# A change to a kernel

A Trainium2 kernel in Tile for eight cores. Each change is traced through the code before it is run; then its result is given, and at the end why.

## The inputs

From the reference program:

~~~python
D_MODEL = 1024
BATCH = 1
SEQ = 256
DEPTH = 2
GRID_W = 64
CTX_LEN = 256
N_HEADS = 16
N_KV_HEADS = 4
HEAD_DIM = 64
GROUP = N_HEADS // N_KV_HEADS
ROPE_THETA = 10000.0
ROPE_PAIRS_PER_AXIS = HEAD_DIM // 4
Q_BLOCK = 128
D_CONV = D_MODEL
CONV_K = 31
CONV_PAD = (CONV_K - 1) // 2
D_FF = 2816
N_EXPERTS = 8
TOP_K = 2
D_EXPERT = 3584
MOE_BLOCK = 128
N_BRANCHES = 2
N_MOD = 6
EPS = 1e-6
Q_W = N_HEADS * HEAD_DIM
KV_W = N_KV_HEADS * HEAD_DIM
OFF_K = Q_W
OFF_V = OFF_K + KV_W
OFF_CONV = OFF_V + KV_W
OFF_GATE = OFF_CONV + 2 * D_CONV
IN_W = OFF_GATE + N_BRANCHES * D_MODEL
N_DENSE = (DEPTH + 1) // 2
N_MOE = DEPTH // 2
kernel_name = "hybrid_gqa_conformer_moe_dit"
_drawn_inputs = setup_float32
def setup_float32(seed: int = 0) -> dict:
    key = jax.random.key(0)
    ks = iter(jax.random.split(key, 40))
    def nrm(shape, scale):
        return jax.random.normal(next(ks), shape, jnp.float32) * scale
    def gain(shape):
        return 1.0 + nrm(shape, 0.02)
    D = D_MODEL
    return {
        "x": nrm((BATCH, SEQ, D), 1.0),
        "c": nrm((BATCH, D), 1.0),
        "ctx": nrm((BATCH, CTX_LEN, D), 1.0),
        "c_ctx": nrm((D,), 1.0),
        "w_ada": nrm((DEPTH, D, N_MOD * D), D ** -0.5),
        "b_ada": nrm((DEPTH, N_MOD * D), 0.02),
        "g_mix": gain((DEPTH, D)),
        "g_ffn": gain((DEPTH, D)),
        "w_in": nrm((DEPTH, D, IN_W), D ** -0.5),
        "q_norm": gain((DEPTH, HEAD_DIM)),
        "k_norm": gain((DEPTH, HEAD_DIM)),
        "w_attn_o": nrm((DEPTH, Q_W, D), Q_W ** -0.5),
        "conv_dw": nrm((DEPTH, CONV_K, D_CONV), CONV_K ** -0.5),
        "conv_b": nrm((DEPTH, D_CONV), 0.02),
        "conv_ln_g": gain((DEPTH, D_CONV)),
        "conv_ln_b": nrm((DEPTH, D_CONV), 0.02),
        "w_conv_o": nrm((DEPTH, D_CONV, D), D_CONV ** -0.5),
        "w_out": nrm((DEPTH, D, D), D ** -0.5),
        "w_ff_gate": nrm((N_DENSE, D, D_FF), D ** -0.5),
        "w_ff_up": nrm((N_DENSE, D, D_FF), D ** -0.5),
        "w_ff_down": nrm((N_DENSE, D_FF, D), D_FF ** -0.5),
        "w_router": nrm((N_MOE, D, N_EXPERTS), D ** -0.5),
        "b_router": nrm((N_MOE, N_EXPERTS), 0.01),
        "w_moe_gate": nrm((N_MOE, N_EXPERTS, D, D_EXPERT), D ** -0.5),
        "w_moe_up": nrm((N_MOE, N_EXPERTS, D, D_EXPERT), D ** -0.5),
        "w_moe_down": nrm((N_MOE, N_EXPERTS, D_EXPERT, D), D_EXPERT ** -0.5),
        "g_final": gain((D,)),
    }
def setup_float32(seed=0):
    import zlib
    import numpy as np
    out = dict(_drawn_inputs(seed))
    spreads = {}
    factors = {'q_norm': 8.0,
     'k_norm': 8.0,
     'conv_b': 6.684,
     'conv_ln_g': 2.709,
     'conv_ln_b': 3.606,
     'g_final': 7.786,
     'b_router': 3.212}
    for name, (base, spread) in spreads.items():
        noise = np.random.default_rng([zlib.crc32(name.encode()), seed]).standard_normal(out[name].shape)
        drawn = base * np.exp(spread * noise) if base else spread * noise
        out[name] = __import__('jax').numpy.asarray(drawn.astype(out[name].dtype))
    for name, factor in factors.items():
        out[name] = (out[name] * factor).astype(out[name].dtype)
    return out
def setup_inputs():
    return {k: jnp.asarray(v).astype(jnp.bfloat16) for k, v in setup_float32(0).items()}
~~~

## The kernel

This version passes the check below. Parts that the changes do not touch are left out, as marked.

~~~python
import numpy as np
import ml_dtypes
import concourse.bass as bass
import concourse.tile as tile
from concourse import mybir
F32 = mybir.dt.float32
F16 = mybir.dt.float16
B16 = mybir.dt.bfloat16
I32 = mybir.dt.int32
A = mybir.ActivationFunctionType
OP = mybir.AluOpType
AX = mybir.AxisListType
ENG = mybir.EngineType
ALL8 = ("core_a", "core_b", "hbm")
EPS = 1e-6
BIG = 11264
def input_shard_spec():
    return {
# ... lines 19 to 27 left out
        "w_ff_gate": (None, None, ALL8),
        "w_ff_up": (None, None, ALL8),
        "w_ff_down": (None, ALL8, None),
        "w_router": (None, ALL8, None),
        "w_moe_gate": (None, None, None, ALL8),
        "w_moe_up": (None, None, None, ALL8),
        "w_moe_down": (None, None, ALL8, None),
# ... lines 35 to 61 left out
def kernel(tc, ins, outs):
    nc = tc.nc
    V, S, T, G = nc.vector, nc.scalar, nc.tensor, nc.gpsimd
    pid = nc.partition_id()
    kvh = pid // 2
    grp = [list(range(8))]
    WAIT = mybir.DependencyInfo(mybir.DependencyClass.Sync, mybir.DependencyReason.SCHED_ONLY)
    with (
        tc.sbuf_pool(name="cst", bufs=1) as cp,
        tc.sbuf_pool(name="ex", bufs=1) as ep,
        tc.sbuf_pool(name="big", bufs=6) as bp,
        tc.sbuf_pool(name="act", bufs=1) as ap,
    ):
        pctx = tc.psum_pool(name="ps", bufs=1)
        pcur = [pctx.__enter__(), 6]
        def mmt(shape=(128, 512), name="mm"):
            return pcur[0].tile(list(shape), F32, name=name, tag="mm", bufs=pcur[1])
        def smt(shape, name="sm"):
            return pcur[0].tile(list(shape), F32, name=name, tag="sm", bufs=2)
        gate = {"after": None}
        def wdma(out, in_):
            d = nc.sync.dma_start(out=out, in_=in_)
# ... lines 84 to 89 stand in the diff
        s0 = s0ctx.__enter__()
        tf_np, tb_np, io_np = _tables()
        bA, bB, bC, bF, bM0, bM1 = [big(n) for n in ("bA", "bB", "bC", "bF", "M0", "M1")]
        crow = cp.tile([16, 128], B16, name="crow")
        xf = s0.tile([128, 4, 1024], B16, name="xf")
        xo = s0.tile([128, 4, 128], B16, name="xo")
        tb = cp.tile([128, tb_np.shape[1]], B16, name="tb")
        nc.sync.dma_start(out=xf[:, 0:2, :], in_=ins["x"][0].rearrange("(i p) f -> p i f", p=128))
        nc.scalar.dma_start(out=crow[0:8, :], in_=ins["c"][0, :].rearrange("(k f) -> k f", f=128))
        nc.scalar.dma_start(out=crow[8:16, :], in_=ins["c_ctx"][:].rearrange("(k f) -> k f", f=128))
        nc.scalar.dma_start(out=tb[:], in_=nc.inline_tensor(tb_np, name="tb_c")[:, :])
        nc.sync.dma_start(out=xf[:, 2:4, :], in_=ins["ctx"][0].rearrange("(i p) f -> p i f", p=128))
        adc = bC[:, 0:2048].rearrange("p (k j f) -> p k j f", k=8, j=2)
        wad = ins["w_ada"][0].rearrange("(k p) (j f) -> p k j f", p=128, f=1024)
        for j in (1, 0):
            nc.sync.dma_start(out=adc[:, :, j, :], in_=wad[:, :, j, bass.ds(pid * 128, 128)])
        nc.scalar.dma_start(out=xo[:, 0:2, :], in_=ins["x"][0][:, bass.ds(pid * 128, 128)].rearrange("(i p) f -> p i f", p=128))
        nc.scalar.dma_start(out=xo[:, 2:4, :], in_=ins["ctx"][0][:, bass.ds(pid * 128, 128)].rearrange("(i p) f -> p i f", p=128))
        WIN = ((0, 1536, 128), (128, 2560, 128), (256, 0, 128), (448, 1024, 64), (512, 1280, 64), (576, 3584, 128), (704, 4608, 128))
        def load_win(l, b, parts):
            t = b[:, 0:6656].rearrange("p (k f) -> p k f", k=8)
# ... lines 111 to 124 stand in the diff
            nc.scalar.dma_start(out=rows[16 + 6 * l:22 + 6 * l, :],
                                in_=ins["b_ada"][l].rearrange("(j f) -> j f", f=1024)[:, bass.ds(pid * 128, 128)])
        for nm, r in (("g_mix", 28), ("g_ffn", 30), ("conv_b", 32), ("conv_ln_g", 34), ("conv_ln_b", 36)):
            nc.gpsimd.dma_start(out=rows[r:r + 2, :], in_=ins[nm][:, :])
        for nm, r in (("q_norm", 39), ("k_norm", 41)):
            for hh in range(2):
                nc.gpsimd.dma_start(out=rows[r:r + 2, hh * 64:hh * 64 + 64], in_=ins[nm][:, :])
        nc.scalar.dma_start(out=rows[43:105, :], in_=ins["conv_dw"].rearrange("l k f -> (l k) f"))
        tf = cp.tile([128, tf_np.shape[1]], F32, name="tf")
# ... lines 134 to 138 left out
        hs16 = cp.tile([128, 2], F16, name="hs16")
        V.tensor_copy(hs16[:], tb[:, 640:642])
        id16 = cp.tile([128, 128], F16, name="id16")
        V.tensor_copy(id16[:], idb)
        one16 = cp.tile([128, 1], F16, name="one16")
        V.memset(one16[:], 1.0)
        oneb = cp.tile([128, 1], B16, name="oneb")
        V.memset(oneb[:], 1.0)
        epst = cp.tile([128, 2], F32, name="epst")
        V.memset(epst[:, 0:1], EPS)
# ... lines 149 to 154 stand in the diff
        c_ps = smt([128, 16])
        T.matmul(c_ps[:], crow[:], tb[0:16, 0:16], start=True, stop=True)
        cth = cp.tile([128, 16], F32, name="cth")
        S.activation(cth[:], c_ps[:], A.Tanh, scale=0.5)
        V.tensor_scalar(cth[:], cth[:], 0.5, 0.5, OP.mult, OP.add)
        V.tensor_tensor(cth[:], cth[:], c_ps[:], OP.mult)
        cs = cp.tile([128, 8, 4], F16, name="cs")
        ctv = cth[:].rearrange("p (v k) -> p k v", v=2)
        V.tensor_copy(cs[:, :, 0:2], ctv)
        V.tensor_tensor(cs[:, :, 2:4], ctv, cs[:, :, 0:2], OP.subtract)
        def warm(n):
            w = smt([128, 512], name="warm")
            for _ in range(n):
                T.matmul(w[:], idb, tb[:, 0:512], start=True, stop=True)
        def colls(bufs, n):
            return tc.collective(replica_groups=grp, shared_outs=[b[:] for b in bufs], sems=n)
        def ag(cc, sem, dst, src):
            inc = cc.remote_dma_broadcast_einops(dst, src, remote_sem=sem, repeat="R p f -> S p R f")
            cc.wait_inc(sem, inc, acquire=[dst])
        def a2a(cc, sem, dst, src):
            inc = cc.remote_dma_broadcast_einops(dst, src, remote_sem=sem, rearrange="R p S f -> S p R f")
            cc.wait_inc(sem, inc, acquire=[dst])
        def vec(r, l=0):
            return vt[:, r + l:r + l + 1]
        mod = [cp.tile([128, 6, 2], F32, name=f"mod{l}") for l in range(2)]
        modx = [cp.tile([128, 6, 2], F32, name=f"modx{l}") for l in range(2)]
        def mod_scale(l, js):
            for j in js:
                if j in (1, 4):
                    V.tensor_scalar(modx[l][:, j, :], mod[l][:, j, :], 1.0, vec(28 if j == 1 else 30, l), OP.add, OP.mult)
                elif j in (2, 5):
                    V.tensor_scalar(modx[l][:, j, :], mod[l][:, j, :], 0.5, None, OP.mult)
        EA = ep.tile([128, 8, 512], F16, name="EA")
        EB = ep.tile([128, 8, 512], F16, name="EB")
        EC = ep.tile([128, 8, 512], F16, name="EC")
        mr0 = ep.tile([128, 8, 20], F32, name="mr0")
        sb0 = ep.tile([128, 8, 8], F32, name="sb0")
        sb1 = ep.tile([128, 8, 4], F32, name="sb1")
        sb2 = ep.tile([128, 8, 4], F32, name="sb2")
        sc0 = ep.tile([128, 8, 4], F32, name="sc0")
        sc1 = ep.tile([128, 8, 26], F32, name="sc1")
        EAf = EA[:].rearrange("p r f -> p (r f)")
        EBf = EB[:].rearrange("p r f -> p (r f)")
        X = ap.tile([128, 512], F32, name="X")
        h_own = ap.tile([128, 512], F16, name="h_own")
        def split2(pool, r32, shape, nm):
            hi = pool.tile(list(shape), B16, name=f"sh{nm}")
            lo = pool.tile(list(shape), B16, name=f"sl{nm}")
            V.tensor_copy(hi[:], r32)
            V.tensor_tensor(lo[:], r32, hi[:], OP.subtract)
            return hi, lo
        def token_bcast(out_ps, hl, ntile):
            for i in range(ntile):
                for j, t in enumerate(hl):
                    T.matmul(out_ps[:, i * 128:(i + 1) * 128], t[:, i:i + 1].to_broadcast([128, 128]), idb, start=j == 0, stop=j == 1)
        def norm_own(pool, cc, sem, dst, Xsrc, a, sh, out16, nm):
            sq = pool.tile([128, 512], B16, name=f"sq{nm}")
            S.activation(sq[:], Xsrc, A.Square)
            ps = smt([128, 4])
            for i in range(4):
                T.matmul(ps[:, i:i + 1], sq[:, i * 128:(i + 1) * 128], oneb[:], start=True, stop=True)
            st = pool.tile([128, 4], F32, name=f"st{nm}")
            V.tensor_copy(st[:, 0:4], ps[:])
            ag(cc, sem, dst[:], st[:])
# ... lines 219 to 225 stand in the diff
            rb = mmt()
            token_bcast(rb, hl, 4)
            for v in range(2):
                sl = slice(v * 256, (v + 1) * 256)
                tmp = pool.tile([128, 256], F32, name=f"nt{nm}{v}")
                V.scalar_tensor_tensor(tmp[:], Xsrc[:, sl], a[:, v:v + 1], rb[:, sl], OP.mult, OP.mult)
                S.activation(out16[:, sl], tmp[:], A.Identity, bias=sh[:, v:v + 1])
            warm_act(A.Tanh, out16[0:1, 0:1])
        def make_diag(l, b):
            d = b[:, 6144:6144 + 31 * 128].rearrange("p (k f) -> p k f", k=31)
            for k in range(31):
                eng = G if k % 3 == 2 else V
                eng.tensor_scalar(d[:, k, :], idb, vec(43 + 31 * l + k), 0.5, OP.mult, OP.mult)
            return d
        def mix(l, pool, cc, sems, win, prj, hall, hlo, zall, oall, mall, statb, modx, diag, hook):
            nq = 4 if l == 0 else 2
            nt = nq * 128
            nseg = nq // 2
            fine = hlo is not None
            wc, wo, wu = prj
            def proj(o, n=nt, lo=False):
                ps = mmt((128, n))
                srcs = [hall, hlo] if lo else [hall]
                for s_, src in enumerate(srcs):
                    for k in range(8):
                        i = T.matmul(ps[:], win[:, k, o:o + 128], src[:, k, 0:n],
                                     start=s_ == 0 and k == 0, stop=s_ == len(srcs) - 1 and k == 7)
                return ps, i
            zp = pool.tile([128, nseg, 286], F16, name=f"zp{l}")
# ... lines 255 to 265 left out
            for which in range(2):
                rg = pool.tile([128, 128], B16, name=f"rg{l}{which}")
                V.tensor_scalar(rg[:], rotb, vec(39 if which == 0 else 41, l), None, OP.mult)
                rgs.append(rg)
# ... lines 270 to 272 left out
            ga, gi = proj(0)
            hook("inproj", gi)
            gg, _ = proj(128)
            tg = pool.tile([128, nt], F32, name=f"tg{l}")
            S.activation(tg[:], gg[:], A.Tanh, scale=0.5)
            V.scalar_tensor_tensor(zp[:, :, 15:271], tg[:].rearrange("p (s t) -> p s t", s=nseg), 1.0,
                                   ga[:].rearrange("p (s t) -> p s t", s=nseg), OP.add, OP.mult)
            G.tensor_copy(win[:, :, 384:448], win[:, :, 448:512])
            sq2 = [pool.tile([128, nt], F16, name=f"qs{l}", tag="q1"), pool.tile([128, 512], F16, name=f"ks{l}", tag="k1")]
            raw, t1s = [], []
            for which in range(2):
                nn = nq if which == 0 else 4
                ps, _ = proj(256, lo=fine) if which == 0 else proj(384, 512, lo=fine)
# ... lines 286 to 301 left out
            for k in range(31):
                T.matmul(cv[:], diag[:, k, :], zp[:, :, k:k + 256], start=k == 0, stop=k == 30)
                if k == 9:
                    st_ps = smt([128, 4, 4])
                    for i in range(4):
                        if i < nq:
                            T.matmul(st_ps[:, i, 0:2], sq2[0][:, i * 128:(i + 1) * 128], hs16[:], start=True, stop=True)
                        T.matmul(st_ps[:, i, 2:4], sq2[1][:, i * 128:(i + 1) * 128], hs16[:], start=True, stop=True)
                    S.activation(rs[:, 0:nq, 0:2], st_ps[:, 0:nq, 0:2], A.Sqrt, scale=64.0, bias=eps64)
                    S.activation(rs[:, :, 2:4], st_ps[:, :, 2:4], A.Sqrt, bias=eps1)
                    V.reciprocal(rs[:], rs[:])
                    rhl = split2(pool, rs[:], [128, 4, 4], f"rs{l}")
                    for which in range(2):
                        ro = mmt((128, 256))
# ... lines 316 to 320 left out
                        G.tensor_tensor(t1s[which][:, 0:256], t1s[which][:, 0:256], t2[:], OP.add)
                if k == 17:
                    for which in (1, 0):
                        nn = nq if which == 0 else 4
                        rb = mmt((128, nn * 128))
# ... lines 326 to 336 left out
                        if fine:
                            l16 = pool.tile([128, nn * 128], F16, name=f"l16{l}{which}")
                            (G if which else V).tensor_tensor(l16[:], t1[:], h16[:], OP.subtract)
                        hl[which] = (h16, l16)
            (qh, ql), (kh, kl) = hl[0], hl[1]
            zc = pool.tile([128, nt], F16, name=f"zc{l}")
            S.activation(zc[:], cv[:], A.Identity, bias=vec(32, l))
            zq = pool.tile([128, nt], B16, name=f"zq{l}")
            V.tensor_tensor(zq[:], zc[:], zc[:], OP.mult)
            v_ps = mmt((128, 4, 64))
            for i in range(4):
                for k in range(8):
                    vi = T.matmul(v_ps[:, i, :], hall[:, k, i * 128:(i + 1) * 128], win[:, k, 512:576], start=k == 0, stop=k == 7)
            hook("conv", vi)
            cs_ps = smt([128, nq, 2])
            for i in range(nq):
                T.matmul(cs_ps[:, i, 0:1], zc[:, i * 128:(i + 1) * 128], one16[:], start=True, stop=True)
                T.matmul(cs_ps[:, i, 1:2], zq[:, i * 128:(i + 1) * 128], oneb[:], start=True, stop=True)
            cst = pool.tile([128, nq * 2], F32, name=f"cst{l}")
            V.tensor_copy(cst[:], cs_ps[:].rearrange("p i s -> p (i s)"))
            ag(cc, sems[0], statb[:], cst[:])
            S.copy(vx[:, :, 0:64], v_ps[:])
            def rowmax(h):
                hp = slice(h * 64, h * 64 + 64)
                for i in range(nq):
                    n = 512 if i < 2 else 256
                    sp = mmt((128, n))
# ... lines 364 to 384 stand in the diff
            V.tensor_copy(mxv[:, :, 0:4], mh[:])
# ... lines 386 to 401 stand in the diff
                hp = slice(h * 64, h * 64 + 64)
                nk = 4 if seg == 0 else 2
                po = h * hw // 2 + seg * 4
                qsl = slice(seg * 256, (seg + 1) * 256)
                for kt2 in range(nk // 2):
                    sp = mmt((128, 2, 256))
                    for kq in range(2):
                        kt = kt2 * 2 + kq + (2 if seg else 0)
                        ksl = slice(kt * 128, (kt + 1) * 128)
                        T.matmul(sp[:, kq, :], kh[hp, ksl], qh[hp, qsl], start=True, stop=False, skip_group_check=True)
                        if fine:
                            T.matmul(sp[:, kq, :], kl[hp, ksl], qh[hp, qsl], start=False, stop=False, skip_group_check=True)
                            T.matmul(sp[:, kq, :], kh[hp, ksl], ql[hp, qsl], start=False, stop=False, skip_group_check=True)
                        for i in range(2):
                            j = seg * 2 + i
                            T.matmul(sp[:, kq, i * 128:(i + 1) * 128], nsel[hp, j:j + 1].to_broadcast([64, 128]), mt[hp, :],
# ... lines 418 to 432 stand in the diff
                op = mmt((128, 4, 65))
                for i in range(2):
                    for h in range(2):
                        po = h * hw // 2 + seg * 4
                        for kt in range(nk):
                            T.matmul(op[:, i * 2 + h, :], pts[:, po + kt, i * 128:(i + 1) * 128],
                                     vx[:, kt + (2 if seg else 0), :], start=kt == 0, stop=kt == nk - 1)
                rc = pool.tile([128, 4], F32, name=f"rc{l}{seg}")
                V.reciprocal(rc[:], op[:, :, 64])
                V.tensor_tensor(o16[:, seg * 2:seg * 2 + 2, :].rearrange("p i (h d) -> p (i h) d", h=2), op[:, :, 0:64],
                                rc[:].unsqueeze(2).to_broadcast([128, 4, 64]), OP.mult)
            ot_ps = mmt((128, nt))
            for i in range(nq):
                T.matmul(ot_ps[:, i * 128:(i + 1) * 128], o16[:, i, :], id16[:], start=True, stop=True)
# ... lines 447 to 481 stand in the diff
            tc.manual_schedule(engines={ENG.PE, ENG.DVE, ENG.Activation, ENG.Pool, ENG.SP}),
        ):
            sm = cc.sems
            ss = s0.tile([128, 4], F32, name="ss")
            jk0 = s0.tile([128, 1024], B16, name="jk0")
            jk1 = s0.tile([128, 1024], B16, name="jk1")
            for i in (0, 2):
                S.activation(jk0[:], xf[:, i, :], A.Square, accum_out=ss[:, i:i + 1])
                V.scalar_tensor_tensor(jk1[:], xf[:, i + 1, :], 1.0, xf[:, i + 1, :], OP.mult, OP.mult, accum_out=ss[:, i + 1:i + 2])
            rx = s0.tile([128, 4], F32, name="rx")
            S.activation(rx[:], ss[:], A.Sqrt, scale=1.0 / 1024, bias=eps1)
            V.reciprocal(rx[:], rx[:])
            rxh = split2(s0, rx[:], [128, 4], "rx")
            xt_ps = mmt()
            for i in range(4):
                T.matmul(xt_ps[:, i * 128:(i + 1) * 128], xo[:, i, :], idb, start=True, stop=True)
            S.copy(X[:], xt_ps[:])
            rb0 = mmt()
            token_bcast(rb0, rxh, 4)
            vt_ps = smt([128, 128])
            T.matmul(vt_ps[:], rows[:], idb, start=True, stop=True)
            vt = cp.tile([128, 128], F32, name="vt")
            V.tensor_copy(vt[:], vt_ps[:])
            th = s0.tile([128, 512], F32, name="th")
            for j in (1, 0):
# ... lines 507 to 509 left out
                V.tensor_scalar(mod[0][:, j, :], mps[:, 0:2], vec(16 + j), None, OP.add)
                V.tensor_tensor(mod[0][:, j, :], mod[0][:, j, :], mps[:, 2:4], OP.add)
                if j == 1:
                    mod_scale(0, (1,))
                    for v in range(2):
                        sl = slice(v * 256, (v + 1) * 256)
                        V.scalar_tensor_tensor(th[:, sl], X[:, sl], modx[0][:, 1, v:v + 1], rb0[:, sl], OP.mult, OP.mult)
            h_lo = s0.tile([128, 512], F16, name="h_lo")
            for v in range(2):
                sl = slice(v * 256, (v + 1) * 256)
                S.activation(h_own[:, sl], th[:, sl], A.Identity, bias=mod[0][:, 0, v:v + 1])
                V.scalar_tensor_tensor(h_lo[:, sl], th[:, sl], mod[0][:, 0, v:v + 1], h_own[:, sl], OP.add, OP.subtract)
            ag(cc, sm[0], EA[:], h_own[:])
            ag(cc, sm[1], EB[:], h_lo[:])
            warm_act(A.Tanh, h_own[0:1, 0:1])
            warm(9)
            diag0 = make_diag(0, bC)
            ffn = [bB[:, 0:2816].rearrange("p (k f) -> p k f", k=8), bB[:, 2816:5632].rearrange("p (k f) -> p k f", k=8),
                   bB[:, 5632:8704].rearrange("p (k f) -> p k f", k=3)]
            adr = [bC[:, 2048:6144], bM1[:, 0:6144]]
            cs_own = cp.tile([128, 4], F16, name="cs_own")
            V.tensor_copy(cs_own[:], cs[:, bass.ds(pid, 1), :].rearrange("p a f -> p (a f)"))
            fpay = ap.tile([128, 8, 20], F32, name="fpay")
            def mod_rest():
                ps = mmt((128, 8, 10, 4))
                for jj in range(10):
                    for r in range(8):
                        src = adr[0][:, jj * 1024 + r * 128:jj * 1024 + r * 128 + 128] if jj < 4 else \
                            adr[1][:, (jj - 4) * 1024 + r * 128:(jj - 4) * 1024 + r * 128 + 128]
                        T.matmul(ps[:, r, jj, :], src, cs_own[:], start=True, stop=True)
                V.tensor_reduce(fpay[:].rearrange("p r (j v) -> p r j v", v=2),
                                ps[:].rearrange("p r j (h v) -> p r j v h", h=2), AX.X, OP.add)
                a2a(cc, sm[2], mr0[:], fpay[:])
            def mod_finish():
                red = cp.tile([128, 20], F32, name="red")
                V.tensor_reduce(red[:], mr0[:].rearrange("p r f -> p f r"), AX.X, OP.add)
                for l, (j0, c0) in enumerate(((2, 0), (0, 8))):
                    V.tensor_tensor(mod[l][:, j0:6, :], red[:, c0:c0 + (6 - j0) * 2].rearrange("p (j v) -> p j v", v=2),
# ... lines 548 to 571 stand in the diff
                mix(0, mp0, cc, sm[3:7], win0, proj_views(bA), EA, EB, EB[:], EC[:], EA[:], sb0, modx[0], diag0, hook0)
            with tc.sbuf_pool(name="ffn", bufs=1, reuse_waits="tile") as fp:
                mod0, modx0, mod1, modx1 = mod[0], modx[0], mod[1], modx[1]
                norm_own(fp, cc, sm[7], sb1, X[:], modx0[:, 4, :], mod0[:, 3, :], h_own, "n2")
                ag(cc, sm[8], EB[:], h_own[:])
                warm(9)
                wg, wup, wdn = ffn
                hid = fp.tile([128, 3, 512], F16, name="hid")
                for m in range(3):
                    w = 128 if m < 2 else 96
                    g_ps = mmt()
                    u_ps = mmt()
# ... lines 584 to 592 stand in the diff
                    S.activation(tt[0:w], g_ps[0:w, :], A.Tanh, scale=0.5)
                    V.scalar_tensor_tensor(tt[0:w], tt[0:w], 1.0, g_ps[0:w, :], OP.add, OP.mult)
                    V.tensor_tensor(hid[0:w, m, :], tt[0:w], u_ps[0:w, :], OP.mult)
                part = fp.tile([128, 8, 512], F16, name="part")
                for s in range(8):
                    y_ps = mmt()
# ... lines 599 to 601 left out
                    if s % 2:
                        V.tensor_copy(part[:, s, :], y_ps[:])
                    else:
                        S.copy(part[:, s, :], y_ps[:])
                a2a(cc, sm[9], EC[:], part[:])
                warm(9)
# ... lines 608 to 614 stand in the diff
                norm_own(fp, cc, sm[10], sb2, X[:], modx1[:, 1, :], mod1[:, 0, :], h_own, "n3")
                ag(cc, sm[11], EA[:], h_own[:])
                warm(9)
                wrb = cp.tile([128, 8], B16, name="wrb")
                nc.sync.dma_start(out=wrb[:], in_=ins["w_router"][0])
                brb = cp.tile([128, 8], B16, name="brb")
                nc.sync.dma_start(out=brb[:], in_=ins["b_router"][0:1, :].to_broadcast([128, 8]))
                gfb = cp.tile([128, 128], B16, name="gfb")
                nc.sync.dma_start(out=gfb[:], in_=ins["g_final"][bass.ds(pid * 128, 128)].unsqueeze(0).to_broadcast([128, 128]))
                iot = cp.tile([128, 512], F16, name="iot")
# ... lines 625 to 640 stand in the diff
                tc.psum_pool(name="psm", bufs=1, reuse_waits="tile") as pm,
            ):
                pcur[:] = [pm, 4]
                UB = EBf[:, 0:2048].bitcast(B16).rearrange("p (r f) -> p r f", r=8)
                xa = mp.tile([128, 256], F32, name="xa", tag="w1")
                V.tensor_scalar(xa[:], X[:, 0:256], modx1[:, 4, 0:1], None, OP.mult)
                sq = mp.tile([128, 256], B16, name="sqr", tag="w4")
                S.activation(sq[:], X[:, 0:256], A.Square)
# ... lines 649 to 655 left out
                ag(cc, sm[16], sc1[:], rpo[:])
                warm_act(A.Sqrt, rpo[0:1, 0:1])
# ... lines 658 to 661 left out
                ut_ps = mmt((128, 2, 128))
# ... lines 663 to 672 left out
                G.memset(hb, 0.0)
                hids = [mp.tile([128, 4, 256], B16, name=f"hd{i}") for i in range(2)]
                sls = [mp.tile([128, 4, 256], B16, name=f"sl{i}") for i in range(1)]
                for t in hids + sls:
                    G.memset(t[:], 0.0)
                dg = mp.tile([128, 128], F16, name="dg")
                V.tensor_scalar(dg[:], idb, mod1[:, 5, 0:1], None, OP.mult)
                warm(3)
                rr = mp.tile([128, 26], F32, name="rr")
                V.tensor_reduce(rr[:], sc1[:].rearrange("p r f -> p f r"), AX.X, OP.add)
                r2 = mp.tile([128, 2], F32, name="r2")
                S.activation(r2[:], rr[:, 0:18].rearrange("p (i f) -> p i f", f=9)[:, :, 8], A.Sqrt, scale=1.0 / 1024, bias=eps1)
                V.reciprocal(r2[:], r2[:])
                u_own = mp.tile([128, 256], B16, name="u_own", tag="w5")
                for i in range(2):
                    V.scalar_tensor_tensor(u_own[:, i * 128:(i + 1) * 128], ut_ps[:, i, :], r2[:, i:i + 1], shb[:], OP.mult, OP.add)
                ag(cc, sm[17], UB, u_own[:])
                V.tensor_tensor(rr[:, 18:26], rr[:, 18:26], brb[:], OP.add)
# ... lines 691 to 693 left out
                for i in range(2):
                    V.scalar_tensor_tensor(lg[:, i, :], rr[:, i * 9:i * 9 + 8], r2[:, i:i + 1], rr[:, 18:26], OP.mult, OP.add)
# ... lines 696 to 718 left out
                nm = mp.tile([128, 2], F32, name="nm")
# ... lines 720 to 765 left out
                def gate_up(e):
# ... lines 767 to 769 left out
                    for m2 in range(2):
                        gp, up = mmt((128, 2, 256)), ups[m2]
                        for mm_ in range(2):
                            m = m2 * 2 + mm_
                            mo = m * 128 if m < 3 else 320
                            for ps, c0 in ((gp, mo), (up, 448 + mo)):
                                for k in range(8):
                                    T.matmul(ps[:, mm_, :].shape_from_register(pe_sh[e]), g[:, k, c0:c0 + 128],
                                             hp[:, k, :].shape_from_register(pe_sh[e]), start=k == 0, stop=k == 7)
                        S.activation(sl[:, 2 * m2:2 * m2 + 2, :].shape_from_register(ac_sh[e]), gp[:].shape_from_register(ac_sh[e]), A.Silu)
# ... lines 780 to 784 left out
                def down(e):
                    d = moe[e][1]
                    hd = hids[e % 2]
                    for s2 in range(4):
                        ps = mmt((128, 2, 256))
# ... lines 790 to 797 left out
                        else:
                            S.activation(o.shape_from_register(ac_sh[e]), ps[:].shape_from_register(ac_sh[e]), A.Identity)
                    V.tensor_copy(part[:, :, bass.ds(starts[e], 256)], hb)
                def combine_matrix():
                    V.tensor_scalar(dn[:], dn[:], 1.0, None, OP.add)
                    V.reciprocal(dn[:], dn[:])
# ... lines 804 to 808 left out
                    V.tensor_tensor(gp1[:], gp1[:], pos1[:], OP.add)
# ... lines 810 to 815 left out
                    V.tensor_reduce(gg2[:], gx[:], AX.X, OP.add)
                    V.tensor_scalar(gm8[:], gm8[:], 1.0, None, OP.subtract)
                    gs = mp.tile([128, 2, 512], F16, name="gs", tag="w2")
                    gs2 = mp.tile([128, 512], F16, name="gs2")
                    for i in range(2):
                        V.tensor_scalar(gs[:, i, :], iot[:], gm8[:, i, 0:1], gg2[:, i, 0:1], OP.is_equal, OP.mult)
                        V.tensor_scalar(gs2[:], iot[:], gm8[:, i, 1:2], gg2[:, i, 1:2], OP.is_equal, OP.mult)
                        V.tensor_tensor(gs[:, i, :], gs[:, i, :], gs2[:], OP.add)
                    return gs
                def combine_t(gs):
                    gT = mp.tile([128, 4, 256], F16, name="gT")
                    for c2 in range(2):
                        gps = smt([128, 2, 256])
                        for c in range(2):
                            for i in range(2):
                                T.matmul(gps[:, c, i * 128:(i + 1) * 128], gs[:, i, (c2 * 2 + c) * 128:(c2 * 2 + c + 1) * 128],
                                         id16[:], start=True, stop=True)
                        V.tensor_copy(gT[:, c2 * 2:c2 * 2 + 2, :], gps[:])
# ... lines 834 to 850 stand in the diff
                        gT = combine_t(gs)
                    if e + 2 < 8:
                        if e + 3 < 8:
                            sels[e + 3] = sel_of(e + 3)
                        dispatch(e + 2)
                down(7)
                a2a(cc, sm[18], EC[:], part[:, :, 0:512])
                xf_ps = mmt((128, 2, 128))
                for i in range(2):
                    T.matmul(xf_ps[:, i, :], X[:, i * 128:(i + 1) * 128], ident, start=i == 0, stop=False, skip_group_check=True)
                warm(9)
                ysb = mp.tile([128, 4, 128], F16, name="ysb", tag="w1")
                yps = [smt([128, 2, 128]) for _ in range(2)]
                for c in range(4):
                    for r in range(8):
                        T.matmul(yps[c // 2][:, c % 2, :], EC[:, r, c * 128:(c + 1) * 128], dg[:], start=r == 0, stop=r == 7)
# ... lines 867 to 876 left out
                for i in range(2):
                    S.activation(jk[:], xf_ps[:, i, :], A.Square, accum_out=fs[:, i:i + 1])
# ... lines 879 to 883 left out
                V.tensor_tensor(payb[:, 2:4], fs[:], fh[:], OP.subtract)
                fin = EAf[:, 0:2080].rearrange("p (r f) -> p r f", r=8)
                ag(cc, sm[19], fin, pay[:])
                warm_act(A.Sqrt, fs[0:1, 0:1])
# ... lines 888 to 891 left out
                V.tensor_reduce(fr[:], fst[:].rearrange("p i h r -> p i (h r)"), AX.X, OP.add)
                S.activation(fr[:], fr[:], A.Sqrt, scale=1.0 / 1024, bias=eps1)
                V.reciprocal(fr[:], fr[:])
                ob = EBf[:, 0:2048].bitcast(B16).rearrange("p (i r f) -> p i r f", i=2, r=8)
                V.tensor_scalar(ob[:, 0], fin[:, :, 0:128], fr[:, 0:1], None, OP.mult)
                S.activation(ob[:, 1], fin[:, :, 128:256], A.Copy, scale=fr[:, 1:2])
                nc.sync.dma_start(out=outs[0][0, 0:128, :], in_=ob[:, 0].rearrange("p r f -> p (r f)"))
                nc.scalar.dma_start(out=outs[0][0, 128:256, :], in_=ob[:, 1].rearrange("p r f -> p (r f)"))
~~~

## The check

Each version is built for the chip and then run in the instruction-level simulator with its race detector on. The run must end, and the outputs must be finite and agree with the reference within bounds. A version can fail by a data race, a semaphore race, a deadlock, NaN or inf, wrong values, a read of memory that it has not written, or a refusal by the build. The simulator fills memory that was never written with NaN and refuses most reads of bytes that still belong to an earlier tile. Tile gives a tile its slot at its first write; tiles of one tag take their slots in the order in which the code first writes them, while other ready work may be reordered; a deadlock over slots is found when the kernel is built.

## Change 1, to the kernel above

~~~diff
--- before.py
+++ after.py
@@ -84,6 +84,16 @@
             if gate["after"] is not None:
                 tc.add_manual_dep(d.ins, gate["after"].ins.name, WAIT)
             return d
+        queue = []
+        def later(us, out, in_):
+            queue.append((us, out, in_))
+        def flush(inst, budget):
+            gate["after"] = inst
+            while queue and budget >= queue[0][0] * 0.8:
+                us, out, in_ = queue.pop(0)
+                wdma(out() if callable(out) else out, in_)
+                budget -= us
+            gate["after"] = None
         def big(name):
             return bp.tile([128, BIG], B16, name=name, tag="big")
         s0ctx = tc.sbuf_pool(name="start", bufs=1)
@@ -111,14 +121,15 @@
             w = ins["w_in"][l].rearrange("(k p) f -> p k f", p=128)
             for o, off, n in parts:
                 ix = pid if n == 128 else kvh
-                wdma(t[:, :, o:o + n], w[:, :, off:off + (1024 if n == 128 else 256)][:, :, bass.ds(ix * n, n)])
+                later(1.46 if n == 128 else 0.73, t[:, :, o:o + n], w[:, :, off:off + (1024 if n == 128 else 256)][:, :, bass.ds(ix * n, n)])
             return t
         def proj_views(b):
             return [b[:, 6656 + 1024 * i:6656 + 1024 * (i + 1)].rearrange("p (k f) -> p k f", k=8) for i in range(3)]
         def load_proj(l, b):
             for t, nm in zip(proj_views(b), ("w_conv_o", "w_attn_o", "w_out")):
-                wdma(t, ins[nm][l].rearrange("(k p) f -> p k f", p=128))
+                later(1.46, t, ins[nm][l].rearrange("(k p) f -> p k f", p=128))
         win0 = load_win(0, bA, WIN[:4])
+        flush(None, 99)
         rows = cp.tile([128, 128], B16, name="rows")
         V.memset(rows[:], 0.0)
         for l in range(2):
@@ -149,6 +160,8 @@
         V.memset(epst[:, 1:2], 64 * EPS)
         eps1, eps64 = epst[:, 0:1], epst[:, 1:2]
         scr = cp.tile([128, 4], F32, name="scr")
+        mhalf = cp.tile([128, 4], F32, name="mhalf")
+        V.memset(mhalf[:], -0.5)
         def warm_act(func, src):
             S.activation(scr[0:1, 0:1], src, func, scale=0.0)
         warm_act(A.Tanh, epst[0:1, 0:1])
@@ -219,7 +232,8 @@
             warm_act(A.Sqrt, st[0:1, 0:1])
             warm(5)
             r = pool.tile([128, 4], F32, name=f"r{nm}")
-            V.tensor_reduce(r[:], dst[:].rearrange("p r f -> p f r"), AX.X, OP.add)
+            ri = V.tensor_reduce(r[:], dst[:].rearrange("p r f -> p f r"), AX.X, OP.add)
+            flush(ri, 2.9)
             S.activation(r[:], r[:], A.Sqrt, scale=1.0 / 1024, bias=eps1)
             V.reciprocal(r[:], r[:])
             hl = split2(pool, r[:], [128, 4], nm)
@@ -364,21 +378,10 @@
                     T.matmul(sp[:], qh[hp, i * 128:(i + 1) * 128], kh[hp, 512 - n:512], start=True, stop=True)
                     V.tensor_reduce(mr[:, h, i:i + 1], sp[:], AX.X, OP.max)
             rowmax(0)
-            sr = pool.tile([128, nq, 2], F32, name=f"sr{l}")
-            V.tensor_reduce(sr[:].rearrange("p i s -> p (i s)"), statb[:].rearrange("p r f -> p f r"), AX.X, OP.add)
-            V.tensor_scalar(sr[:], sr[:], 1.0 / 1024, None, OP.mult)
-            vr = pool.tile([128, 2, nq], F32, name=f"vr{l}")
-            V.tensor_tensor(vr[:, 0, :], sr[:, :, 0], sr[:, :, 0], OP.mult)
-            V.tensor_tensor(vr[:, 0, :], sr[:, :, 1], vr[:, 0, :], OP.subtract)
-            V.tensor_scalar(vr[:, 0, :], vr[:, 0, :], 0.0, None, OP.max)
-            S.activation(vr[:, 0, :], vr[:, 0, :], A.Sqrt, bias=eps1)
             rowmax(1)
             tga = pool.tile([128, nt], F32, name=f"tga{l}")
             tgc = pool.tile([128, nt], F32, name=f"tgc{l}")
-            S.activation(tga[:], proj(576)[0][:], A.Tanh, scale=0.5)
-            V.reciprocal(vr[:, 0, :], vr[:, 0, :])
-            V.tensor_tensor(vr[:, 1, :], vr[:, 0, :], sr[:, :, 0], OP.mult)
-            vhl = split2(pool, vr[:], [128, 2, nq], f"vr{l}")
+            S.activation(tgc[:], proj(704)[0][:], A.Tanh, scale=0.5)
             mh = pool.tile([128, 2, 4], B16, name=f"mh{l}")
             V.tensor_copy(mh[:], mr[:])
             mxv = mx[:].rearrange("p (h f) -> p h f", h=2)
@@ -386,16 +389,16 @@
             V.tensor_tensor(mxv[:, :, 4:8], mr[:], mxv[:, :, 0:4], OP.subtract)
             mt_ps = smt([128, 128])
             T.matmul(mt_ps[:], mx[:], ident, start=True, stop=True)
+            sr = pool.tile([128, nq, 2], F32, name=f"sr{l}")
+            si = V.tensor_reduce(sr[:].rearrange("p i s -> p (i s)"), statb[:].rearrange("p r f -> p f r"), AX.X, OP.add)
+            hook("stat", si)
+            vr = pool.tile([128, 2, nq], F32, name=f"vr{l}")
+            V.scalar_tensor_tensor(vr[:, 0, :], sr[:, :, 0], -1.0 / 1024, sr[:, :, 0], OP.mult, OP.mult)
             mt = pool.tile([128, 128], B16, name=f"mt{l}")
             V.tensor_copy(mt[:], mt_ps[:])
-            b1 = mmt((128, nt))
-            b2 = mmt((128, nt))
-            for j, b in enumerate((b1, b2)):
-                token_bcast(b, [t[:, j, :] for t in vhl], nq)
-            zn = pool.tile([128, nt], F32, name=f"zn{l}", tag="z2")
-            V.tensor_tensor(zn[:], zc[:], b1[:], OP.mult)
-            V.tensor_tensor(zn[:], zn[:], b2[:], OP.subtract)
-            S.activation(tgc[:], proj(704)[0][:], A.Tanh, scale=0.5)
+            V.tensor_tensor(vr[:, 0, :], vr[:, 0, :], sr[:, :, 1], OP.add)
+            V.tensor_scalar(vr[:, 0, :], vr[:, 0, :], 0.0, 1024 * EPS, OP.max, OP.add)
+            G.tensor_tensor(vr[:, 0, :], vr[:, 0, :], mhalf[:, 0:nq], OP.pow)
             hw = 8 if nseg == 1 else 12
             pts = pool.tile([128, hw, 256], F16, name=f"pts{l}")
             def expo(h, seg):
@@ -418,15 +421,25 @@
                                      start=False, stop=True, skip_group_check=True)
                     S.activation(pts[:, po + kt2 * 2:po + kt2 * 2 + 2, :], sp[:], A.Exp)
             expo(0, 0)
+            V.scalar_tensor_tensor(vr[:, 1, :], vr[:, 0, :], 1.0 / 32, sr[:, :, 0], OP.mult, OP.mult)
+            V.tensor_scalar(vr[:, 0, :], vr[:, 0, :], 32.0, None, OP.mult)
+            vhl = split2(pool, vr[:], [128, 2, nq], f"vr{l}")
+            b1 = mmt((128, nt))
+            b2 = mmt((128, nt))
+            for j, b in enumerate((b1, b2)):
+                token_bcast(b, [t[:, j, :] for t in vhl], nq)
+            zn = pool.tile([128, nt], F32, name=f"zn{l}", tag="z2")
+            V.tensor_tensor(zn[:], zc[:], b1[:], OP.mult)
+            V.tensor_tensor(zn[:], zn[:], b2[:], OP.subtract)
+            expo(1, 0)
             S.activation(tg[:], zn[:], A.Tanh, scale=hln[:, 0:1], bias=hln[:, 1:2])
             V.tensor_scalar(zn[:], zn[:], vec(34, l), vec(36, l), OP.mult, OP.add)
             z_own = pool.tile([128, nt], F16, name=f"z_own{l}", tag="q1")
             V.scalar_tensor_tensor(z_own[:], tg[:], 1.0, zn[:], OP.add, OP.mult)
             ag(cc, sems[1], zall, z_own[:])
-            for seg in range(nseg):
+            for seg in range(1, nseg):
                 for h in range(2):
-                    if (h, seg) != (0, 0):
-                        expo(h, seg)
+                    expo(h, seg)
             o16 = pool.tile([128, nq, 128], F16, name=f"o16{l}")
             for seg in range(nseg):
                 nk = 4 if seg == 0 else 2
@@ -447,35 +460,48 @@
             o_own = pool.tile([128, nt], F16, name=f"o_own{l}")
             S.copy(o_own[:], ot_ps[:])
             ag(cc, sems[2], oall, o_own[:])
+            S.activation(tga[:], proj(576)[0][:], A.Tanh, scale=0.5)
             cps = mmt((128, nt))
             for k in range(8):
-                T.matmul(cps[:], wc[:, k, :], zall[:, k, :], start=k == 0, stop=k == 7)
+                ci = T.matmul(cps[:], wc[:, k, :], zall[:, k, :], start=k == 0, stop=k == 7)
+                if k == 0:
+                    hook("zl", ci)
             m2 = pool.tile([128, nt], F32, name=f"m2{l}", tag="z2")
             V.scalar_tensor_tensor(m2[:], tgc[:], 1.0, cps[:], OP.add, OP.mult)
-            hook("oag", None)
             aps = mmt((128, nt))
             for k in range(8):
                 ai = T.matmul(aps[:], wo[:, k, :], oall[:, k, :], start=k == 0, stop=k == 7)
+                if k == 0:
+                    hook("aps", ai)
             V.scalar_tensor_tensor(tga[:], tga[:], 1.0, aps[:], OP.add, OP.mult)
             m_own = pool.tile([128, nt], F16, name=f"m_own{l}", tag="k1")
             V.scalar_tensor_tensor(m_own[:], m2[:], 0.5, tga[:], OP.mult, OP.add)
             ag(cc, sems[3], mall, m_own[:])
-            warm(9 if l == 0 else 5)
+            hook("mwait", None)
+            warm(8)
             wps = mmt((128, nt))
             for k in range(8):
                 wi = T.matmul(wps[:], wu[:, k, :], mall[:, k, :], start=k == 0, stop=k == 7)
-            hook("wout", wi)
+                if k == 0:
+                    hook("wout", wi)
             for v in range(nseg):
                 sl = slice(v * 256, (v + 1) * 256)
                 V.scalar_tensor_tensor(X[:, sl], wps[:, sl], modx[:, 2, v:v + 1], X[:, sl], OP.mult, OP.add)
-        def load_moe(e, b):
-            g = b[:, 0:7168].rearrange("p (k f) -> p k f", k=8)
-            d = b[:, 7168:BIG].rearrange("p (k f) -> p k f", k=4)
-            wdma(g[:, :, 0:448], ins["w_moe_gate"][0, e].rearrange("(k p) f -> p k f", p=128))
-            wdma(g[:, :, 448:896], ins["w_moe_up"][0, e].rearrange("(k p) f -> p k f", p=128))
-            wdma(d[:, 0:3, :], ins["w_moe_down"][0, e][0:384, :].rearrange("(k p) f -> p k f", p=128))
-            wdma(d[:, 3, :], ins["w_moe_down"][0, e][320:448, :])
-            return g, d
+        def load_moe(e, b=None):
+            def tile_of():
+                if e not in moe:
+                    bb = b if b is not None else big(f"M{e}")
+                    moe[e] = (bb[:, 0:7168].rearrange("p (k f) -> p k f", k=8), bb[:, 7168:BIG].rearrange("p (k f) -> p k f", k=4))
+                return moe[e]
+            for c0, nm in ((0, "w_moe_gate"), (448, "w_moe_up")):
+                for kh in (0, 4):
+                    later(1.39, lambda c0=c0, kh=kh: tile_of()[0][:, kh:kh + 4, c0:c0 + 448],
+                          ins[nm][0, e][kh * 128:kh * 128 + 512, :].rearrange("(k p) f -> p k f", p=128))
+            for ko in (0, 2):
+                n = min(2, 3 - ko)
+                later(0.79 * n, lambda ko=ko, n=n: tile_of()[1][:, ko:ko + n, :],
+                      ins["w_moe_down"][0, e][ko * 128:(ko + n) * 128, :].rearrange("(k p) f -> p k f", p=128))
+            later(0.79, lambda: tile_of()[1][:, 3, :], ins["w_moe_down"][0, e][320:448, :])
         moe = {}
         with (
             colls([EA, EB, EC, mr0, sb0, sb1, sb2, sc0, sc1], 24) as cc,
@@ -548,24 +574,31 @@
                                     vt[:, 16 + 6 * l + j0:22 + 6 * l].unsqueeze(2).to_broadcast([128, 6 - j0, 2]), OP.add)
                 mod_scale(0, (2, 4, 5))
                 mod_scale(1, (1, 2, 4, 5))
-            win1 = bF[:, 0:6656].rearrange("p (k f) -> p k f", k=8)
             def hook0(ev, inst):
-                if inst is not None:
-                    gate["after"] = inst
                 if ev == "inproj":
                     load_win(0, bA, WIN[4:])
                     load_proj(0, bA)
-                    wdma(adr[0], ins["w_ada"][0][bass.ds(pid * 128, 128), 2048:6144])
-                    wdma(adr[1], ins["w_ada"][1][bass.ds(pid * 128, 128), :])
-                    wdma(ffn[0], ins["w_ff_gate"][0].rearrange("(k p) f -> p k f", p=128))
-                if ev == "conv":
-                    wdma(ffn[1], ins["w_ff_up"][0].rearrange("(k p) f -> p k f", p=128))
-                    wdma(ffn[2][:, 0:2, :], ins["w_ff_down"][0][0:256, :].rearrange("(k p) f -> p k f", p=128))
-                    wdma(ffn[2][0:96, 2, :], ins["w_ff_down"][0][256:352, :])
-                    moe[0] = load_moe(0, bM0)
-                if ev == "oag":
+                    later(3.14, adr[0], ins["w_ada"][0][bass.ds(pid * 128, 128), 2048:6144])
+                    later(4.77, adr[1], ins["w_ada"][1][bass.ds(pid * 128, 128), :])
+                    later(2.19, ffn[0], ins["w_ff_gate"][0].rearrange("(k p) f -> p k f", p=128))
+                    flush(inst, 99)
+                    later(2.15, ffn[1], ins["w_ff_up"][0].rearrange("(k p) f -> p k f", p=128))
+                    later(1.56, ffn[2][:, 0:2, :], ins["w_ff_down"][0][0:256, :].rearrange("(k p) f -> p k f", p=128))
+                    later(0.6, ffn[2][0:96, 2, :], ins["w_ff_down"][0][256:352, :])
+                    load_moe(0, bM0)
+                    load_win(1, bF, WIN)
+                    load_proj(1, bF)
+                    load_moe(1, bM1)
+                if ev == "stat":
+                    flush(inst, 5.8)
+                if ev == "zl":
+                    flush(inst, 2.8)
+                if ev == "aps":
+                    flush(inst, 2.0)
+                if ev == "mwait":
                     mod_rest()
                 if ev == "wout":
+                    flush(inst, 2.9)
                     mod_finish()
             s0ctx.__exit__(None, None, None)
             with tc.sbuf_pool(name="mix0", bufs=1, reuse_waits="tile") as mp0:
@@ -584,9 +617,8 @@
                     for k in range(8):
                         i0 = T.matmul(g_ps[0:w, :], wg[:, k, m * 128:m * 128 + w], EB[:, k, :], start=k == 0, stop=k == 7)
                     if m == 0:
-                        gate["after"] = i0
-                        load_win(1, bF, WIN)
-                        load_proj(1, bF)
+                        load_moe(2)
+                        flush(i0, 18)
                     for k in range(8):
                         T.matmul(u_ps[0:w, :], wup[:, k, m * 128:m * 128 + w], EB[:, k, :], start=k == 0, stop=k == 7)
                     tt = fp.tile([128, 512], F32, name=f"tt{m}")
@@ -608,7 +640,9 @@
                 diag1 = make_diag(1, bC)
                 r_ps = mmt()
                 for r in range(8):
-                    T.matmul(r_ps[:], id16[:], EC[:, r, :], start=r == 0, stop=r == 7)
+                    ri = T.matmul(r_ps[:], id16[:], EC[:, r, :], start=r == 0, stop=r == 7)
+                    if r == 0:
+                        flush(ri, 2.9)
                 for v in range(2):
                     sl = slice(v * 256, (v + 1) * 256)
                     V.scalar_tensor_tensor(X[:, sl], r_ps[:, sl], modx0[:, 5, v:v + 1], X[:, sl], OP.mult, OP.add)
@@ -625,16 +659,23 @@
                 nc.sync.dma_start(out=iot[:], in_=nc.inline_tensor(io_np, name="iot_c")[:, :])
                 wr32 = cp.tile([128, 8], F32, name="wr32")
                 V.tensor_copy(wr32[:], wrb[:])
+            load_moe(3)
             def hook1(ev, inst):
-                if inst is not None:
-                    gate["after"] = inst
                 if ev == "inproj":
-                    moe[1] = load_moe(1, bM1)
-                    moe[2] = load_moe(2, big("M2"))
+                    flush(inst, 11.5)
                 if ev == "conv":
-                    moe[3] = load_moe(3, big("M3"))
+                    load_moe(4)
+                if ev == "stat":
+                    flush(inst, 4.3)
+                if ev == "zl":
+                    flush(inst, 1.5)
+                if ev == "aps":
+                    flush(inst, 1.5)
+                if ev == "wout":
+                    load_moe(5)
+                    flush(inst, 2.9)
             with tc.sbuf_pool(name="mix1", bufs=1, reuse_waits="tile") as mp1:
-                mix(1, mp1, cc, sm[12:16], win1, proj_views(bF), EA, None, EB[:, :, 0:256], EC[:, :, 0:256], EA[:, :, 0:256], sc0, modx1, diag1, hook1)
+                mix(1, mp1, cc, sm[12:16], bF[:, 0:6656].rearrange("p (k f) -> p k f", k=8), proj_views(bF), EA, None, EB[:, :, 0:256], EC[:, :, 0:256], EA[:, :, 0:256], sc0, modx1, diag1, hook1)
             pctx.__exit__(None, None, None)
             with (
                 tc.sbuf_pool(name="moe", bufs=1, reuse_waits="tile") as mp,
@@ -834,17 +875,15 @@
                     return gT
                 sels[2] = sel_of(2)
                 d0 = dispatch(0)
-                gate["after"] = d0
-                moe[4] = load_moe(4, big("M4"))
-                moe[5] = load_moe(5, big("M5"))
+                flush(d0, 99)
                 dispatch(1)
                 for e in range(8):
                     gate_up(e)
                     if e >= 1:
                         down(e - 1)
                         if e <= 2:
-                            gate["after"] = None
-                            moe[5 + e] = load_moe(5 + e, big(f"M{5 + e}"))
+                            load_moe(5 + e)
+                            flush(None, 99)
                     if e == 0:
                         gs = combine_matrix()
                     if e == 1:
~~~

### Trace

**Step 1. Hunks in order.**
- `queue`, `later`, `flush`: weight DMAs are queued and issued by a budget.
- `load_win`, `load_proj`: pieces go through `later`; `flush(None, 99)` follows the first load into bA.
- `mhalf`: new `[128, 4]` F32 tile of -0.5.
- `norm_own`: `flush(ri, 2.9)` after the reduce.
- Statistics block of `mix`: moved later; Sqrt and reciprocal become `OP.pow` on GpSimd. `proj(704)` moves up.
- b1, b2, zn: moved between `expo(0, 0)` and `expo(1, 0)`.
- `proj(576)` into tga: moved from before the exponentials to after `ag(cc, sems[2], oall, o_own[:])`.
- Hooks renamed: "stat", "zl", "aps", "mwait", "wout". `mod_rest` moves after the send to `mall`.
- `load_moe`: lazy tile M{e} of tag "big", seven pieces.
- `hook0`, the FFN, `hook1` and the expert phase: budgets for the flushes.

**Step 2. Is every weight issued before its reader in the code?** The test is `budget >= queue[0][0] * 0.8`.

hook0 "inproj": 18.13 of work under 99, so all of it goes out, adr[0], adr[1] and ffn[0] included. Then ffn[1], two pieces of ffn[2], moe0 (7), win1 (7), proj1 (3) and moe1 (7) are queued.

- "stat" 5.8: 2.15 leaves 3.65, 1.56 leaves 2.09, 0.6 leaves 1.49, 1.39 leaves 0.10.
- "zl" 2.8: two of 1.39. "aps" 2.0: one, leaving 0.61, below 1.264.
- "wout" 2.9: 1.58 and 0.79, leaving 0.53.
- "n2" 2.9: the last 0.79 of moe0, then win1's first 1.46, leaving 0.65.
- FFN m == 0, budget 18: the other six of win1 are 7.30 and proj1 is 4.38, leaving 6.32; four of moe1 leave 0.76.

So ffn precedes the FFN, moe0 precedes `gate_up(0)`, and win1 and proj1 are complete before `mix(1, ...)`. The r_ps flush takes 1.58 and 0.79; "n3" takes moe1's last piece and M2's first. The rest leaves by hook1's flushes, `flush(d0, 99)` and `flush(None, 99)`, ahead of the gate_up that uses it. No unwritten weight is read.

**Step 3. Can the slots of "big" stall?** Six buffers hold bA, bB, bC, bF, bM0, bM1. M2's first write is in "n3", after the last read of bA (`wu` of mix 0). M3's is in hook1 "inproj": 11.5 minus 4.17, 1.58, 0.79, 0.79 leaves 4.17, three pieces of M3; bB's last reader is the FFN. For M4: "stat" 4.3 takes 1.39, 1.58, 0.79; "zl" takes 0.79 and leaves 0.71; "aps" 1.5 issues M4's first piece. bC's last reader is `diag[:, k, :]` in the convolution, earlier in PE order. M5 follows d0, with bF finished. M6 and M7 follow `down(0)` and `down(1)`. Each release precedes its taker; no cycle.

Does moe1 overwrite adr[1] in bM1? `mod_rest` reads adr[1] inside mix 0, and moe1 is written in the FFN, so Tile orders the write behind the read.

**Step 4. Is the new statistic the same number?** vr0 = -s²/1024 + q, which is 1024·var. Adding `1024 * EPS` and raising to -0.5 gives p = rstd/32. vr1 = p·s/32, which is 32·p·(s/1024), the mean times rstd. vr0 is scaled by 32 after vr1 reads it. All operands are F32 in SBUF, so GpSimd touches no PSUM. The Trainium skill does not say whether GpSimd has `pow`; that stays open, with small weight. `mhalf` is memset before use.

**Step 5. PSUM slots and reused tags.** b1 and b2 are freed by the two zn operations, which stand before `expo(1, 0)`; those need only zc and vr. `proj(576)` is freed by a Tanh behind `S.copy(o_own[:], ot_ps[:])`, and ot_ps is earlier on PE. Tag "z2" passes from zn to m2 after z_own has read zn. For l = 1, `range(1, nseg)` is empty and both heads have run. `mod_finish` still precedes the X update that reads `modx[:, 2]`. None of these blocks.

**Step 6. Shared buffers: who orders a peer's write against a local read?** In mix 0, hall = EA, hlo = EB, zall = EB, oall = EC, mall = EA. A peer's `ag` writes this core's EA by remote DMA. `acquire=[dst]` on `wait_inc` concerns the receiving core's own instructions; the sender must learn from something it waited for that the readers are done.

For EB: a peer sends z only after `statb` has arrived from every core. This core's cst is computed from cs_ps, behind the lo projections on PE. That read of hlo is covered.

For EA before the change: a peer's m_own needs aps, and aps needs `oall` from all eight cores. This core's o_own comes from ot_ps, and both `proj(576)` and `proj(704)` stood before ot_ps on PE. The Trainium skill's TensorE page states that matmuls start and complete in program order. Arrival of this core's o therefore proved that its reads of EA were done.

**Step 7. The same chain after the change.** `proj(704)` still precedes ot_ps; closed. The new order for the other is:

`ag(cc, sems[2], oall, o_own[:])`
`S.activation(tga[:], proj(576)[0][:], A.Tanh, scale=0.5)`

`proj(576)` runs eight matmuls over `src[:, k, 0:n]` with src = EA. The o send waits for o_own, not for these matmuls. Let core 0 be slow after its send. Core 1 has o from all eight, finishes its own `proj(576)`, cps and aps, forms m_own and issues `ag(cc, sems[3], mall, m_own[:])`, writing a 512-column F16 slice of core 0's EA. Core 0 may be at k = 0 or k = 7 of its gate projection, reading that slice.

Does another message close it? z left before o. The `mod_rest` payload on sm[2] now goes out after the m send. m_own on core 1 depends on its own tga, not on core 0's. Nothing tells core 1 that core 0 has finished. One `tc.collective` spans the whole kernel; no printed line shows a ready signal per send, and the old code ordered its reuses by data alone.

**Step 8. Mix 1.** mall = `EA[:, :, 0:256]` and `proj(576)` reads hall 0:256: the same bytes and the same missing order. fin and UB come behind sm[16] and later messages, so they are covered.

**Step 9. Weighing.** Weights, slots, arithmetic and tags hold. The one broken ordering is the remote write of m into EA against the PE read by `proj(576)`, met first in mix 0. By usual timing the read finishes first, so values would likely be right, but no semaphore orders the pair, and a detector that follows orderings should report it. Doubt remains over a handshake hidden in the collective. The forecast is a data race.

Verdict before the run: it fails with a data race (chance of passing: 27 in 100).

### Result

The version failed with a data race.

~~~text
concourse.bass_interp.WorkerRaceCondition: Worker process crashed during simulation: 1 (exit code 1), 2 (exit code 1), 3 (exit code 1), 4 (exit code 1), 5 (exit code 1), 6 (exit code 1), 7 (exit code 1), 8 (exit code 1)
Worker 1 raised bass_rust.RaceCondition: Multi-core race on EA_186: prior op issued by core 0, current op issued by core 5 (detected on core 0)
WRITE(EA_186) without proper synchronization with prior op READ(EA_186) which is core 0 PE instruction #657, but this WRITE is only synchronized with core 0 PE instructions through #645.
Prior Instruction I-785 :  PE Matmult out=[dt.float32@mm_779_set:[[512, 128], [1, 512]]] in=[dt.float16@EA_186_set+2560:[[4096, 128], [1, 512]], dt.bfloat16@bA_119_set+4736:[[11264, 128], [1, 128]]] start_tensor_calc=False stop_tensor_calc=False tile_size=(128, 128) tile_position=(0, 0) ldweights=False  layer=timed_kernel
Current Instruction I-815 :  PL RemoteDMABroadcastHostgenTriggerAnt wait:S[DVE_88]>=105 out=[dt.float16@EA_186_set:[[4096, 128], [1, 4096]]] in=[dt.float16@m_own0_813_set:[[512, 128], [1, 512]]] contiguous_bytes=1024 remote_sem=107 remote_sem_name=collective_6_88 local_sem_update=SyncUpdate(sync_type='semaphore', id=146, ant_name='DMAHOSTGEN2_88', update_mode='sem-add-imm', update_value=16, update_reg=None) src_stride_d=0 src_stride_i=262144 src_stride_j=0 dst_stride_s=1024 dst_stride_i=262144 dst_stride_j=0 dim_i=128 dim_j=1 dst_shared=False cce=0 cce_dtype=0 replica_group_size=8 port_peer_on [cut]
Prior Instruction Traceback:
File "kernel.py", line 605, in kernel
mix(0, mp0, cc, sm[3:7], win0, proj_views(bA), EA, EB, EB[:], EC[:], EA[:], sb0, modx[0], diag0, hook0)
File "kernel.py", line 463, in mix
S.activation(tga[:], proj(576)[0][:], A.Tanh, scale=0.5)
File "kernel.py", line 265, in proj
i = T.matmul(ps[:], win[:, k, o:o + 128], src[:, k, 0:n],
~~~

## Trying a fix

Step 7 found it. Core 5's m broadcast (I-815) is ordered through core 0's PE #645; the read #657 is `proj(576)`, at offset 2560 = 5·512, the slice core 5 writes. The message is cut later. The matmuls must precede `ot_ps`, which mends mix 1 (step 8) too.

~~~diff
--- before.py
+++ after.py
@@ -455,4 +455,5 @@
                 V.tensor_tensor(o16[:, seg * 2:seg * 2 + 2, :].rearrange("p i (h d) -> p (i h) d", h=2), op[:, :, 0:64],
                                 rc[:].unsqueeze(2).to_broadcast([128, 4, 64]), OP.mult)
+            gt_ps = proj(576)[0]
             ot_ps = mmt((128, nt))
             for i in range(nq):
@@ -461,5 +462,5 @@
             S.copy(o_own[:], ot_ps[:])
             ag(cc, sems[2], oall, o_own[:])
-            S.activation(tga[:], proj(576)[0][:], A.Tanh, scale=0.5)
+            S.activation(tga[:], gt_ps[:], A.Tanh, scale=0.5)
             cps = mmt((128, nt))
             for k in range(8):
~~~

The eight reads of EA now precede `ot_ps` on PE, so the o message of each core vouches for them before any peer can send m. The Tanh stays after the o send and reads only PSUM. `gt_ps` holds one of six "mm" slots across `ot_ps`, but its Tanh waits for nothing later, so no cycle arises. The remaining risk is a fault in the later flushes, mix 1 or the expert phase that this race hid. Chance of passing: 82 in 100.

The patched version passed the check.

The run confirms order between the gate reads and the peers' m writes, in both mixes; the patch was not run on a chip. It cures the fault. The eight matmuls leave their place behind the o send, so that overlap is given up; the Tanh stays. "must precede `ot_ps`" is too strong: a separate handshake could serve. "waits for nothing later" overlooks `S.copy(o_own[:], ot_ps[:])`, ahead of the Tanh on Activation.

## Why change 1 failed

The deciding rule is what `wait_inc` does, read with the code. `acquire=` orders only the receiver's own accesses, so a sender must learn from something it waited for that a peer's readers are done, and in this code that is a message from the peer. Before the change, `proj(576)` stood before `ot_ps`, and o protected it.

On a chip the write still has to follow core 5's receipt of o, its own products and a DMA, while core 0's reads come directly behind `ot_ps`, so only the checker objects (not run).

The trace in hindsight. The forecast was right, and by the real cause. Step 7 decided it: it set the o send, which "waits for o_own, not for these matmuls", against the peer's m write into EA.

One detail of step 7 is false: core 1 fills slice 1 of EA, which core 0 reads only at k = 1, so at "k = 0 or k = 7" it is not "reading that slice". Step 1 also lists "wout" among the renamed hooks, but the old code already had `hook("wout", wi)`, and "stat", "zl" and "aps" are new. Neither slip touches the verdict. The budgets recount: 18.13 at "inproj", 0.10 left after "stat", 0.76 left after the FFN flush, 4.17 left for M3.

Step 4 left `pow` on GpSimd open; the patched version keeps it and passes, which settles the build and the simulator. Step 9's doubt over "a handshake hidden in the collective" is settled: none orders this pair. Its "usual timing" was a guess. Step 8's mix 1 fault was not reached by the failing run; the patched version lacks it, since the repair is inside `mix`.

To carry over. When a read of a buffer that peers overwrite by remote broadcast is moved later, check that some message the peers wait for before overwriting is still ordered after that read, be it by engine order, by the data it carries or by a separate handshake; `acquire=` on the receiver does not protect the read.
